# A change to a kernel

A Trainium2 kernel in raw Bass. Each change is traced through the code before it is run; then its result is given, and at the end why.

## The inputs

From the reference program:

~~~python
D_MODEL = 1024
BATCH = 1
SEQ = 512
DEPTH = 2
CHUNK = 64
N_MIXERS = 4
RMS_EPS = 1e-6
A_HEADS = 16
A_HEAD_DIM = D_MODEL // A_HEADS
A_WIDTH = A_HEADS * A_HEAD_DIM
A_LEFT_CHUNKS = 8
A_BAND = (A_LEFT_CHUNKS + 1) * CHUNK
A_MAX_REL = 256
A_REL_SIZE = (CHUNK - 1) + A_MAX_REL + 1
SG_FF = 6 * D_MODEL
SG_HALF = SG_FF // 2
SG_GROUPS = 8
SG_WINDOW = 128
GLA_HEADS = 4
GLA_KEY_WIDTH = D_MODEL // 2
GLA_VALUE_WIDTH = D_MODEL
GLA_DK = GLA_KEY_WIDTH // GLA_HEADS
GLA_DV = GLA_VALUE_WIDTH // GLA_HEADS
GLA_GATE_RANK = 16
GLA_TAU = 16.0
GLA_IN_WIDTH = 2 * GLA_KEY_WIDTH + 2 * GLA_VALUE_WIDTH + GLA_GATE_RANK
SB_HEADS = 16
SB_HEAD_DIM = D_MODEL // SB_HEADS
SB_WIDTH = SB_HEADS * SB_HEAD_DIM
SB_BLOCK = 128
FFN_HIDDEN = 4 * D_MODEL
DEPTH_2 = 1
ATTN_WIDTH = 512
N_HEADS = 8
HEAD_DIM = 64
N_KV_GROUPS = 2
HEADS_PER_GROUP = N_HEADS // N_KV_GROUPS
KV_WIDTH = N_KV_GROUPS * HEAD_DIM
CMP_LEN = 32
CMP_STRIDE = 16
CMP_HIDDEN = 256
SEL_BLOCK = 64
SEL_TOPN = 16
def setup_inputs(seed=0):
    out = dict(first_inputs(seed))
    for name, value in second_inputs(seed + 1).items():
        if name != "x":
            out[name + "_2"] = value
    return out
def setup_inputs(seed=0):
    import zlib
    import numpy as np
    out = dict(_drawn_inputs(seed))
    spreads = {}
    factors = {'norm_mix': 3.529,
     'a_q_gain': 8.0,
     'a_k_gain': 8.0,
     'a_rel_bias': 3.118,
     'b_v_gain': 6.637,
     'b_b_s': 5.618,
     'b_ada_2': 8.0,
     'norm_g_2': 8.0,
     'q_norm_g_2': 8.0,
     'k_cmp_norm_g_2': 21.679,
     'k_slc_norm_g_2': 8.0,
     'k_win_norm_g_2': 8.0,
     'cmp_pos_k_2': 8.0,
     'cmp_pos_v_2': 8.0,
     'cmp_w1_k_2': 6.278,
     'cmp_w2_k_2': 6.613,
     'ssm_a_re_2': 64.0,
     'ssm_a_im_2': 64.0,
     'ssm_log_dt_2': 64.0,
     'ssm_b_re_2': 64.0,
     'ssm_b_im_2': 64.0,
     'ssm_c_re_2': 64.0,
     'ssm_c_im_2': 64.0,
     'glu_w_2': 3.521,
     'glu_b_2': 200.0}
    for name, (base, spread) in spreads.items():
        noise = np.random.default_rng([zlib.crc32(name.encode()), seed]).standard_normal(out[name].shape)
        drawn = base * np.exp(spread * noise) if base else spread * noise
        out[name] = __import__('jax').numpy.asarray(drawn.astype(out[name].dtype))
    for name, factor in factors.items():
        out[name] = (out[name] * factor).astype(out[name].dtype)
    return out
~~~

## The kernel

This version passes the check below. Parts that the changes do not touch are left out, as marked.

~~~python
import concourse.bass as bass
from concourse import mybir
from concourse.alu_op_type import AluOpType as ALU
from contextlib import ExitStack
import math
F32 = mybir.dt.float32
F32R = mybir.dt.float32r
ACT = mybir.ActivationFunctionType
AX = mybir.AxisListType
P = 128
T = 512
D = 1024
KT = D // P
TT = T // P
HT = T // 2
SLAB = 2048
# ... lines 17 to 36 left out
S_HZ = S_HCV + 3
S_HGLU = S_HZ + 3
S_HOUT = S_HGLU + 1
N_SLABS = S_HOUT + 4
H_SLABS = 0, 1, 2, 3, 4, 13, 6, 7, 14, 9, 10, 5, 8, 11, 12, (16, 0), (18, 0), 15, (16, 1), (18, 1)
# ... lines 42 to 48 stand in the diff
A_HEADS, HD = 16, 64
SG_HALF, SG_GROUPS = 3072, 8
H_HEADS, H_GROUPS, N_BR = 8, 2, 3
CMP_N, CMP_PAD = 31, 32
G_ALL, CH, ST, L = 32, 16, 64, 8
# ... lines 54 to 61 left out
def program(nc, I, out, tab_d, tz_d):
    ctx = ExitStack()
    with ctx:
        sems = {}
        def sem(name):
            if name not in sems:
                sems[name] = ctx.enter_context(nc.semaphore(name))
            return sems[name]
        def sb(name, shape, dt=F32):
            return ctx.enter_context(nc.sbuf_tensor(name, shape, dt))
        ARENA = nc.sbuf_base + 31 & ~31
        placed = [0]
        def at(name, offset, shape, dt=F32):
            size = 4 * math.prod(shape[1:])
            assert ARENA + offset + size <= nc.sbuf_usable_end, (name, offset, size)
            return nc.alloc_sbuf_tensor_at(name, shape, dt, offset=ARENA + offset)
# ... lines 78 to 81 left out
        K = 1024
        placed[0] = 109 * K
        xT = seq("xT", [P, KT, T])
        h_hi = seq("h_hi", [P, KT, T], F32R)
        h_lo = seq("h_lo", [P, KT, T], F32R)
        assert placed[0] == 157 * K
        w_raw = seq("w_raw", [P, 2, SLAB])
        w_hi = seq("w_hi", [P, SLAB], F32R), seq("w_hi1", [P, SLAB], F32R)
        w_lo = seq("w_lo", [P, SLAB], F32R), seq("w_lo1", [P, SLAB], F32R)
        mod = seq("mod", [P, N_ADA])
        mod_b = seq("mod_b", [P, N_ADA])
        mod_s = seq("mod_s", [P, 16])
        norm_g = seq("norm_g", [P, 5, KT])
        mod_a = seq("mod_a", [P, KT])
        ident = seq("ident", [P, P])
        ones = seq("ones", [P, P])
        eps = seq("eps", [P, 1])
        rstd = seq("rstd", [P, 32])
        stat = seq("stat", [P, 32])
        aqk_g = seq("aqk_g", [P, 2])
        bv_g = seq("bv_g", [P, SG_HALF // P])
        neg_max = seq("neg_max", [P, 8])
        row_sum = seq("row_sum", [P, 8])
        row_inv = seq("row_inv", [P, 8])
# ... lines 106 to 117 stand in the diff
        relu2 = at("relu2", 36 * K, [P, 2, T])
        a_qT = at("a_qT", 0, [P, A_HEADS // 2, T])
        a_kT = at("a_kT", 16 * K, [P, A_HEADS // 2, T])
        a_v = at("a_v", 32 * K, [P, TT, D])
        a_qn = at("a_qn", 48 * K, [P, 2, TT, 512])
        a_sq = at("a_sq", 64 * K, [P, TT, 512])
        a_o = at("a_o", 76 * K, [P, TT, D])
# ... lines 125 to 235 left out
        ps = [ctx.enter_context(nc.psum_tensor(f"ps{b}", [P, 512], F32)) for b in range(8)]
# ... lines 237 to 243 left out
            def add(self, name, n=1):
                self.at[name] = self.at.get(name, 0) + n
                return self(name)
            def base(self, name):
                return self.at.get(name, 0)
# ... lines 249 to 257 left out
        def ps_of(c):
            return ps[c.base("bank") % 8]
        def wait(eng, name, value):
            if not isinstance(value, int) or value > 0:
                eng.wait_ge(sem(name), value)
        A_WALK = [("p", 0), ("p", 1), ("x", 0), ("p", 2), ("x", 1), ("p", 3), ("x", 2), ("v", 0), ("x", 3)]
        UNITS_A = [(h + par, it) for h in range(0, A_HEADS, 2) for it in range(TT) for par in range(2)]
        UNITS_H = [(i, it, br, g) for i in range(4) for it in range(TT) for br in (1, 2) for g in range(H_GROUPS)]
# ... lines 266 to 277 left out
        U_STEPS = {step: (n // 3, n % 3) for n, step in enumerate((15, 16, 17, 19, 20, 21, 24, 25, 26, 28, 29, 30))}
        CMP_STEPS = {step: (n // 3, n % 3) for n, step in enumerate((6, 9, 13, 23, 27, 31, 35, 38, 41, 46, 50, 57))}
        CMP_ADD = {16 * i + 22: i for i in range(4)}
        ZA_STEP = SIDE_H.starts[1] + 2
        H_USES = sorted([*SIDE_H.starts, KCT_STEP, *U_STEPS, *CMP_STEPS])
        H_READ = len(SIDE_A.starts) + 1 + H_USES.index(SIDE_H.starts[-1]) + 1
        ZA_READ = len(SIDE_A.starts) + 1 + H_USES.index(SIDE_H.starts[1]) + 1
# ... lines 285 to 300 stand in the diff
                    sp.dma_start(w_raw[:, s, :], I["slabs"][i * 2 + s]).then_inc(sem(f"raw_in{s}"), 16)
            for n, slab in enumerate(H_SLABS):
                sp.wait_ge(sem("lo_done"), S_HQ + n - 1)
                if isinstance(slab, int):
                    sp.dma_start(w_raw[:, n % 2, :], I["slabs"][S_HQ + slab]).then_inc(sem(f"raw_in{n % 2}"), 16)
                else:
                    first, half = slab
                    sp.dma_start(w_raw[:, n % 2, :].rearrange("p (s c) -> p s c", s=2),
                                 I["slabs"][S_HQ + first:S_HQ + first + 2, :, D * half:D * half + D].rearrange("s p c -> p s c"))\
                      .then_inc(sem(f"raw_in{n % 2}"), 16)
            for m in range(KT):
                sp.wait_ge(sem("x_final"), m + 1)
                sp.dma_start(out[:, m, :], xT[:, m, :]).then_inc(sem("stored"), 16)
# ... lines 314 to 321 stand in the diff
                for k in range(k0, k1):
# ... lines 323 to 328 stand in the diff
                if h < A_HEADS:
                    if h >= 4:
                        gp.wait_ge(sem("s_done"), 2 * TT * (h // 2 - 1))
                    gp.dma_start(a_bias[:, h % 4, :], I["a_bias"][h]).then_inc(sem(f"bias_in{h % 4}"), 16)
                if h >= 2:
                    ada(16 + ADA_QKV + h - 2, 16 + ADA_QKV + h - 1)
            def s5_tables(layer):
                first = 48 if layer == 0 else 2 * ADA_TILES
# ... lines 337 to 339 left out
                for b in range(2):
                    blk, k = 2 * layer + b, first + 2 * b * per
                    if blk % 2:
                        gp.wait_ge(sem("tab_done"), blk)
                    gp.dma_start(s5_in[:], I["s5_in"][blk]).then_inc(sem("s5_in"), 16)
                    gp.dma_start(dsk[:], I["dsk"][blk]).then_inc(sem("s5_in"), 16)
                    ada(k + (2 if b else 0), k + per + early + 2)
                    gp.wait_ge(sem("ktp_done"), blk + 1)
# ... lines 348 to 351 left out
                    gp.wait_ge(sem("tab_done"), blk + 1)
                    gp.dma_start(tab_d[blk], s5_tab[:]).then_inc(sem("s5_stored"), 16)
                    ada(k + per + middle + 2, k + 2 * per + (0 if b else 2))
            gp.wait_ge(sem("slab_used"), S_FFN0)
            s5_tables(0)
            gp.wait_ge(sem("slab_used"), S_BV)
            gp.wait_ge(sem("s5_stored"), 16 * (L + 1) * 2)
            gp.dma_start(b_ws[:], I["b_ws"]).then_inc(sem("bws_in"), 16)
            gp.dma_start(b_bs[:], I["b_bs"][0:1].to_broadcast([P, SG_GROUPS, P])).then_inc(sem("bws_in"), 16)
            ada(64, 2 * ADA_TILES)
            gp.wait_ge(sem("slab_used"), S_FFN1)
            s5_tables(1)
            gp.wait_ge(sem("ada_used"), N_ADA)
# ... lines 365 to 379 left out
        def _(pe):
            c = Count()
            mm = nc.tensor.matmul
            def bank(full=False):
                wait(pe, "acc_free", c("bank", -7))
                b = ps_of(c)
                c.add("bank")
                return b
            def three(o, w, x, start, stop, weights_move=False):
                for n, (a, b) in enumerate(((0, 0), (0, 1), (1, 0))):
                    l, r = (x[a], w[b]) if weights_move else (w[a], x[b])
                    last = mm(o, l, r, start=start and n == 0, stop=stop and n == 2)
                return last
            def slab_t(x, nk=KT, tiles=2, ready=None, first=True, final=True, after=None, banks=None, n=T):
                s = c.base("slab") % 2
                wait(pe, "lo_done", c("slab", 1))
                for m in range(tiles):
                    b = banks[m] if banks else bank()
                    for k in range(nk):
                        if ready and m == 0:
                            pe.wait_ge(sem(ready[0]), c(ready[1], k + 1))
                        cols = slice((k * tiles + m) * P, (k * tiles + m + 1) * P)
                        last = three(b[:, 0:n], (w_hi[s][:, cols], w_lo[s][:, cols]), (x[0](k), x[1](k)),
                                     first and k == 0, final and k == nk - 1)
                    last.then_inc(sem("slab_used" if m == tiles - 1 else "acc_full"), 1)
# ... lines 405 to 412 left out
            def panel_natural():
                bs = [bank() for _ in range(TT)]
                for half in range(2):
                    s = c.base("slab") % 2
                    wait(pe, "lo_done", c("slab", 1))
                    for t in range(TT):
                        ts = slice(t * P, (t + 1) * P)
                        for kk in range(4):
                            k, cols = 4 * half + kk, slice(kk * 512, (kk + 1) * 512)
# ... lines 422 to 424 left out
                            last.then_inc(sem("slab_used"), 1)
                        elif half:
                            last.then_inc(sem("acc_full"), 1)
                    c.add("slab")
            norm_banks = {}
            def reserve(half):
                norm_banks[half] = c.base("bank") + 1, bank(), bank()
            def sums(half):
# ... lines 433 to 436 left out
                for t in range(2):
                    ts = slice(HT * half + t * P, HT * half + (t + 1) * P)
                    mm(b[:, t:t + 1], acc[:, ts], ones[:, 0:1], start=True, stop=False)
                    last = mm(b[:, t:t + 1], sq7[:, ts], ones[:, 0:1], start=False, stop=True)
                last.then_inc(sem("nsum"), 1)
            def spread(half):
                n, _, b = norm_banks[half]
                pe.wait_ge(sem("acc_free"), n)
                for t in range(2):
                    j = 2 * half + t
                    last = mm(b[:, t * P:(t + 1) * P], rstd[:, j:j + 1].to_broadcast([P, P]), ident[:], start=True, stop=True)
                last.then_inc(sem("nbc"), 1)
                c.add("halves")
# ... lines 450 to 455 left out
            def half_tiles(x, half, ready, beside):
                for j in range(2):
                    s = (c.base("slab") + j) % 2
                    wait(pe, "lo_done", c("slab", 1 + j))
                    for m in range(2):
                        b = bank()
                        for k in range(KT):
                            ready(k)
                            cols, ts = slice((k * 2 + m) * P, (k * 2 + m + 1) * P), slice(HT * half, HT * half + HT)
# ... lines 465 to 467 left out
                        last.then_inc(sem("slab_used" if half and m else "acc_full"), 1)
                if half:
                    c.add("slab", 2)
            def tail(x, ready=None):
# ... lines 472 to 474 left out
                def beside(j, m, k):
                    if (j, m, k) == (0, 0, 7):
                        sums(0)
                    if (j, m, k) == (0, 1, 5):
                        spread(0)
                half_tiles(x, 0, lambda k: None, lambda j, m, k: None)
                reserve(0)
                half_tiles(x, 1, lambda k: None, beside)
            def head():
                def beside(j, m, k):
                    if (j, m, k) == (0, 0, KT - 1):
                        sums(1)
                    if (j, m, k) == (0, 1, 5):
                        spread(1)
                reserve(1)
# ... lines 490 to 498 stand in the diff
                        s = (c.base("slab") + j) % 2
                        wait(pe, "lo_done", c("slab", 1 + j))
                        for t in range(2):
                            ts = slice(HT * half + t * P, HT * half + (t + 1) * P)
                            for kk in range(4):
                                k, cols = 4 * j + kk, slice(kk * 512, (kk + 1) * 512)
                                h_ready(half, k)
                                last = three(bs[t][:], (w_hi[s][:, cols], w_lo[s][:, cols]), (h_hi[:, k, ts], h_lo[:, k, ts]),
                                             k == 0, k == KT - 1, weights_move=True)
                            if half and t:
                                last.then_inc(sem("slab_used"), 1)
# ... lines 510 to 516 stand in the diff
                c.add("slab", 2)
                c.add("norms")
            def transposes(src, signal, parts=P):
                b, col = bank(), 0
                for a in src:
                    w = a.shape[0]
                    last = nc.tensor.transpose(b[0:a.shape[-1], col:col + w], a, ident[0:w, 0:w])
# ... lines 524 to 567 left out
                last.then_inc(sem("slab_used" if u % plan.uses == plan.uses - 1 else "acc_full"), 1)
# ... lines 569 to 585 left out
            def ffn():
                hid = tile_of(hid_hi, hid_lo)
                for q in range(QUARTERS):
# ... lines 589 to 593 left out
                        slab_t(H)
                    if q == QUARTERS - 1:
                        tail(hid, ready=("hid_lo_done", "hid"))
                        s5_stage(15)
                    else:
# ... lines 599 to 618 stand in the diff
                    pe.wait_ge(sem("qn_done"), TT * (p + 1))
                    for b in range(4):
                        transposes([a_qn[:, p % 2, t, b * P:(b + 1) * P] for t in range(TT)], "xp_full")
            pe.wait_ge(sem("acc_free"), c("bank"))
            def score_a(u):
                h, it = u
                r = slice(HD * (h % 2), HD * (h % 2) + HD)
# ... lines 626 to 630 left out
            def pair_a(u, k, sl):
                t, cols = u % TT, slice(k * 256, (k + 1) * 256)
                return (ps[7][:, 0:256], (w_hi[sl][:, cols], w_lo[sl][:, cols]),
# ... lines 634 to 681 left out
            for kind in range(2):
                pe.wait_ge(sem("bl_done"), kind + 1)
                b = bank()
                for half in range(2):
                    s = c.base("slab") % 2
                    wait(pe, "lo_done", c("slab", 1))
                    for k in range(KT):
                        cols, j = slice(k * 256, (k + 1) * 256), 8 * half + k
                        last = three(b[0:2 * CMP_PAD, 0:256], (w_hi[s][:, cols], w_lo[s][:, cols]), (bl_hi[:, j, :], bl_lo[:, j, :]),
                                     j == 0, j == 15, weights_move=True)
                    last.then_inc(sem("slab_used"), 1)
# ... lines 693 to 699 left out
            pe.wait_ge(sem("acc_free"), c("bank"))
# ... lines 701 to 810 left out
                last.then_inc(sem("slab_used" if o % 4 == 3 else "acc_full"), 1)
# ... lines 812 to 840 left out
                last.then_inc(sem("slab_used" if m == 3 else "acc_full"), 1)
            c.add("slab")
            for slot in range(2):
                wait(pe, "lo_done", c("slab", 1))
                for pair in range(2):
                    bs = bank(), bank()
# ... lines 847 to 855 left out
                          .then_inc(sem("slab_used" if (pair, j) == (1, 1) else "acc_full"), 1)
                c.add("slab")
        @block.scalar
        def _(act):
            c = Count()
            A = nc.scalar.activation
            def split():
                n = c.base("split")
                if c.reg is None and n >= N_SLABS:
                    return
                s = n % 2
                act.wait_ge(sem(f"raw_in{s}"), (c("split", -s) if c.reg is None else c("split", -s)) * 8 + 16)
                wait(act, "slab_used", c("split", -1))
                A(w_hi[s][:], w_raw[:, s, :], ACT.Copy).then_inc(sem("hi_done"), 1)
                c.add("split")
            def full(m, tiles=2):
                if m == tiles - 1:
                    act.wait_ge(sem("slab_used"), c("slab", 1))
                else:
                    act.wait_ge(sem("acc_full"), c.add("full"))
# ... lines 876 to 881 left out
                c.add("bank", tiles)
                c.add("slab")
            def natural(use, begun=False):
                if not begun:
                    split()
                c.add("slab")
                natural_end(use)
# ... lines 889 to 893 left out
            def head_natural(use):
                head()
                c.add("slab")
                for t in range(2):
                    use(t, full(t, TT))
                split()
                for t in range(2, TT):
                    use(t, full(t, TT))
                c.add("slab")
            def square(o, half):
                act.wait_ge(sem("acc_free"), c("bank"))
                i = o if half is None else o + 3 * half
                ts = slice(0, T) if half is None else slice(HT * half, HT * half + HT)
# ... lines 907 to 910 left out
                else:
                    wait(act, "nacc", 9 * (c.base("tails") - 1) + i - 2)
                    to = sq_x[:, i % 2, 0:T if half is None else HT]
                A(to, xT[:, o, ts], ACT.Square).then_inc(sem("nsq"), 1)
            def tail():
# ... lines 916 to 924 left out
                for o in range(4, KT):
                    c.add("bank")
                    c.add("full")
                    if o == KT - 1:
                        A(stat[:, 8:9], eps[:], ACT.Sqrt)
                    square(o, 0)
                root(0)
                high_norm(0, split)
                for o in range(4, KT):
                    c.add("bank")
                    c.add("slab" if o % 2 else "full")
# ... lines 936 to 957 stand in the diff
                split()
                root(1)
                high_norm(1)
            def side(plan, s, place):
                if plan.slab(s):
                    split()
                u = plan.copy(s)
                if u is not None:
                    if u % plan.uses == plan.uses - 1:
                        c.add("slab")
                        act.wait_ge(sem("slab_used"), c("slab"))
                    else:
                        act.wait_ge(sem("acc_full"), c.add("full"))
                    o = place(u)
                    A(o, ps[7][:, 0:o.shape[-1]], ACT.Copy).then_inc(sem("side_free"), 1)
            def u_copy(b, part):
                act.wait_ge(sem("u_full"), 3 * b + part + 1)
                if part < 2:
                    o = U[:, :, 64 * part:64 * part + 64].rearrange("n g (j c) -> n j g c", c=CH)
                    A(o, ps[7][0:NCH, :].rearrange("n (j g c) -> n j g c", j=4, g=8), ACT.Copy).then_inc(sem("side_free"), 1)
                else:
                    A(UT[:, GB * b:GB * b + GB, :], ps[7][:].rearrange("p (g n) -> p g n", n=NCH), ACT.Copy).then_inc(sem("side_free"), 1)
            def attention_a(place):
                for s in range(NUA + 3):
# ... lines 982 to 989 left out
                    if s < NUA:
# ... lines 991 to 994 left out
                        A(a_p[:, s % 5, 0:n], a_p[:, s % 5, 0:n], ACT.Exp, bias=neg_max[:, s % 8:s % 8 + 1], scale=-1.0,
                          accum_out=row_sum[:, s % 8:s % 8 + 1]).then_inc(sem("p_ready"), 1)
# ... lines 997 to 1020 left out
            def ffn():
                for q in range(QUARTERS):
                    if q == 0:
                        head()
                        for g in range(8):
# ... lines 1026 to 1031 left out
                            A(relu[:, g % 2, 0:HT], b[:, 0:HT], ACT.Relu).then_inc(sem("relu_done"), 1)
# ... lines 1033 to 1055 left out
                            skip_t()
            def high_half(g, behind):
                ts = slice(HT * (g // 4), HT * (g // 4) + HT)
                act.wait_ge(sem("acc_free"), c("bank", -behind))
                A(hid_hi[:, g % 4, ts], relu2[:, g % 2, 0:HT], ACT.Copy).then_inc(sem("hid_hi_done"), 1)
# ... lines 1061 to 1083 stand in the diff
                        wait(act, "a_red", p)
                        act.wait_ge(sem("acc_free"), c("bank"))
                        A(a_sq[:, t, :], a_qn[:, p % 2, t, :], ACT.Square).then_inc(sem("a_sq_done"), 1)
                    natural(square_a, p == 0)
                    act.wait_ge(sem("a_red"), p + 1)
                    A(rstd[:], stat[:], ACT.Sqrt, bias=eps[:], scale=1.0 / HD).then_inc(sem("a_std"), 1)
                elif kind == "v":
                    natural(None)
# ... lines 1092 to 1094 left out
            for i in range(KT):
                act.wait_ge(sem("xo_full"), i + 1)
                A(h_hi[:, i, :], ps_of(c)[:], ACT.Copy).then_inc(sem("xo_hi"), 1)
# ... lines 1098 to 1105 left out
            A(stat[:, 0:TT], stat[:, 0:TT], ACT.Sqrt, bias=eps[:], scale=1.0 / SG_HALF).then_inc(sem("v_std"), 1)
            for ch in range(CHUNKS):
                for s in range(4):
                    split()
                    for m in range(2):
                        b = full(m)
                        wait(act, "acc_free", c("bank", -1))
                        A(b_u[:], b[:], ACT.Gelu).then_inc(sem("bu_done"), 1)
                        c.add("bank")
                        act.wait_ge(sem("acc_free"), c("bank"))
# ... lines 1116 to 1156 left out
            for s in range(NUH + 3):
# ... lines 1158 to 1179 left out
                if s < NUH:
# ... lines 1181 to 1184 left out
                    A(h_p[:, s % 5, 0:n], h_p[:, s % 5, 0:n], ACT.Exp, bias=neg_max[:, s % 8:s % 8 + 1], scale=-1.0,
                      accum_out=row_sum[:, s % 8:s % 8 + 1]).then_inc(sem("hp_ready"), 1)
# ... lines 1187 to 1217 left out
                    act.wait_ge(sem("acc_free"), c("bank", -2))
# ... lines 1219 to 1224 left out
        def _(dve):
            c = Count()
            V = nc.vector
            tt, ts_, stt, cp = V.tensor_tensor, V.tensor_scalar, V.scalar_tensor_tensor, V.tensor_copy
            def step(ins, *more):
                for i in (ins, *more):
                    i.then_inc(sem("dve_step"), 1)
                    c.add("step")
                dve.wait_ge(sem("dve_step"), c("step"))
            def split():
                n = c.base("split")
                if c.reg is None and n >= N_SLABS:
                    return
                s = n % 2
                dve.wait_ge(sem("hi_done"), c("split", 1))
                tt(w_lo[s][:], w_raw[:, s, :], w_hi[s][:].bitcast(F32), ALU.subtract).then_inc(sem("lo_done"), 1)
                c.add("split")
            def full(m, tiles=2):
                if m == tiles - 1:
                    dve.wait_ge(sem("slab_used"), c("slab", 1))
                else:
                    dve.wait_ge(sem("acc_full"), c.add("full"))
                b = ps_of(c)
                c.add("bank")
                return b
            def free(ins, n=1):
                ins.then_inc(sem("acc_free"), n)
            def freed():
                dve.wait_ge(sem("acc_free"), c("bank"))
# ... lines 1254 to 1265 stand in the diff
            ada_base = [0]
            def ada_put():
                n, first = c.base("ada") - ada_base[0], c("ada", ada_base[0] - c.base("ada"))
                dve.wait_ge(sem("ada_used"), c("ada"))
                tt(mod[:, bass.ds(first, n)], mod_s[:, 0:n], mod_b[:, bass.ds(first, n)], ALU.add).then_inc(sem("mod_done"), 1)
                c.add("mod")
                dve.wait_ge(sem("mod_done"), c("mod"))
                ada_base[0] = c.base("ada")
# ... lines 1274 to 1282 left out
            def add_square(o, half=None):
                n, i = c.base("tails") - 1, o + 3 * (half or 0)
                ts = slice(0, T) if half is None else slice(HT * half, HT * half + HT)
                dve.wait_ge(sem("nsq"), 12 * n + 1 + o + 4 * (half or 0))
                wait(dve, "nacc", 9 * n + i - 1)
                tt(acc[:, ts], acc[:, ts], sq_x[:, i % 2, 0:T if half is None else HT], ALU.add).then_inc(sem("nacc"), 1)
            def residual_half(g, o, half):
                b = full(o % 2 if half else 0)
                ts = slice(HT * half, HT * half + HT)
# ... lines 1292 to 1294 left out
            def tail(g, extra=lambda s: None):
# ... lines 1296 to 1308 left out
                for o in range(4, KT):
                    residual_half(g, o, 0)
                    add_square(o - 1, 0 if o > 4 else None)
                    if o == 5:
                        scales()
                invert(0)
                apply(0, split)
                for o in range(4, KT):
                    residual_half(g, o, 1)
                    if o > 4:
                        add_square(o - 1, 1)
            SHIFT = 0, 24, 48, 72, 96
            def scales():
                i = c.base("tails")
# ... lines 1323 to 1341 stand in the diff
                            free(ins)
# ... lines 1343 to 1349 stand in the diff
            def head():
                split()
                invert(1)
                apply(1)
            def natural(use, tiles=0, begun=False):
                if not begun:
                    split()
                c.add("slab")
                ada(tiles, 0)
                natural_end(use)
# ... lines 1360 to 1364 left out
            def head_natural(use):
                head()
                c.add("slab")
                for t in range(2):
                    use(t, full(t, TT))
                split()
                for t in range(2, TT):
                    use(t, full(t, TT))
                c.add("slab")
            def ffn(g, layer):
                per, slots = ADA_FFN[layer]
                for q in range(QUARTERS):
                    def beside(s):
# ... lines 1378 to 1422 left out
            def low_half(o):
                ts = slice(HT * (o // 4), HT * (o // 4) + HT)
# ... lines 1425 to 1531 left out
            def s5_stage(s):
# ... lines 1533 to 1547 left out
                elif s == 7:
                    h_cos()
                elif s == 8:
                    chunk_angles(32)
                elif s == 9:
# ... lines 1553 to 1575 stand in the diff
                    step(V.reciprocal(stat[:], rstd[:]))
                    for t in range(TT):
                        q = a_qn[:, p % 2, t, :].rearrange("p (h d) -> p h d", d=HD)
                        tt(q, q, stat[:, 8 * t:8 * t + 8].unsqueeze(2).to_broadcast([P, 8, HD]), ALU.mult).then_inc(sem("qn_done"), 1)
                elif kind == "v":
                    natural(lambda t, b: free(cp(a_v[:, t, p * 512:(p + 1) * 512], b[:])), 4)
                else:
                    for i in range(4):
                        dve.wait_ge(sem("xp_full"), 4 * p + i + 1)
                        o = (a_qT if p < 2 else a_kT)[:, 4 * (p % 2) + i, :]
                        free(ts_(o, ps_of(c)[:], aqk_g[:, p // 2:p // 2 + 1], HD ** -0.5 if p < 2 else 1.0, ALU.mult, ALU.mult))
                        c.add("bank")
            ada_put()
# ... lines 1589 to 1629 left out
            for p in range(6):
# ... lines 1631 to 1633 left out
                def sq(t, b):
                    dve.wait_ge(sem("bv_done"), TT * p + t + 1)
                    v = b_v[:, t, p * 512:(p + 1) * 512]
                    free(V.tensor_tensor_reduce(out=b[:], in0=v, in1=v, scale=1.0, scalar=0.0, op0=ALU.mult, op1=ALU.add,
                                                accum_out=vss[:, t, p:p + 1]))
# ... lines 1639 to 1775 left out
                dve.wait_ge(sem("slab_used"), c("slab", 1))
# ... lines 1777 to 1960 left out
    def natural(w):
        K, N = w.shape
        return w.reshape(K // 512, 4, 128, N // 512, 512).transpose(3, 0, 2, 1, 4).reshape(-1, 128, SLAB)
    def transposed(w):
        K, N = w.shape
# ... lines 1966 to 1976 left out
    cols = np.cumsum([0, 512] + [128] * 6 + [512, 24, 512, 512])
# ... lines 1978 to 1984 left out
    slabs = np.concatenate([natural(a_in[:, :2560]), transposed(a_in[:, 2560:]), transposed(a["a_w_out"][0])] + ffn(0)
                           + [natural(b_in[:, SG_HALF:])] + b_slabs + ffn(1)
                           + [natural(heads(q, 64)), natural(np.concatenate([ksl, kwn, vsl, vwn], 1)),
                              transposed(np.concatenate([kcr, vcr], 1)), za[:1]] + down(a["cmp_w1_k_2"][0], 2) + [za[1:]]
                           + down(a["cmp_w1_v_2"][0], 2) + [transposed(z_s), transposed(u), glu, transposed(w_out)])
    assert slabs.shape == (N_SLABS, 128, SLAB), slabs.shape
    col = lambda v: v.reshape(-1, 128).T
    ada = lambda m: m.T.reshape(-1, 128, D)
    A = {"slabs": slabs, "ada": np.concatenate([ada(a["ada_w"][0]), ada(a["ada_w"][1]), ada(a["w_ada_2"][0])]),
         "xT": a["x"][0].T.reshape(KT, 128, T).transpose(1, 0, 2), "ident": np.eye(128),
         "norm_g": np.stack([col(a["norm_mix"][0]), col(a["norm_ffn"][0]), col(a["norm_mix"][1]), col(a["norm_ffn"][1]),
                             col(a["norm_g_2"][0])], 1),
         "mod_b": np.concatenate([col(a["ada_b"][0]), col(a["ada_b"][1]), col(a["b_ada_2"][0])], 1),
         "aqk_g": np.stack([np.tile(a["a_q_gain"][0], 2), np.tile(a["a_k_gain"][0], 2)], 1),
         "bv_g": col(a["b_v_gain"][0]), "c": np.concatenate([a["c"], a["c_2"]])}
    p, y = np.arange(128)[:, None], np.arange(T)[None, :]
    bias = a["a_rel_bias"][0][:, np.clip(p - y + 384, -63, 256) + 63]
# ... lines 2002 to 2023 left out
    half = np.repeat([-1.0, 1.0], 64)
# ... lines 2025 to 2036 left out
    arrays, I = {}, {}
# ... lines 2038 to 2040 left out
        I[name] = nc.dram_tensor(f"in_{name}", v.shape, F32, kind="ExternalInput").ap()
# ... lines 2042 to 2048 left out
~~~

## The check

Each version is built for the chip and then run in the instruction-level simulator with its race detector on. The run must end, and the outputs must be finite and agree with the reference within bounds. A version can fail by a data race, a semaphore race, a deadlock, NaN or inf, wrong values, a read of memory that it has not written, or a refusal by the build. The simulator fills memory that was never written with NaN and refuses most reads of bytes that still belong to an earlier tile. The race detector takes semaphore waits and drains, with what follows from them, as order. Queue order serves between TensorE's matmuls and transposes, except in the row-tile case below; on another engine it does not order a compute instruction's write after an earlier compute instruction's read, whatever the distance. It also counts as data races, when nothing orders them, two engines on one PSUM bank and 32-partition quadrant, reads included; two matmuls from different row tiles of one tiling mode into one bank and quadrant; and two Pool instructions in which different Q7 cores both read or both write the same 16 partitions, the cores being counted from each operand's start partition. A wait on an engine's compute instruction covers its earlier compute instructions. Most reads of SBUF or PSUM bytes last written under another tensor's name are refused, padding included.

## Change 1, to the kernel above

~~~diff
--- before.py
+++ after.py
@@ -42,7 +42,7 @@
 ADA_TILES = 48
 ADA2_TILES = 24
 N_ADA = 2 * ADA_TILES + ADA2_TILES
-ADA_FIRST = 12
+ADA_FIRST = 16
 ADA_QKV = 16
 ADA_FFN = (4, (0, 2, 4, 5)), (6, (0, 1, 2, 3, 4, 5))
 ADA_BV = 0, 4, 4, 5, 4, 4
@@ -106,12 +106,13 @@
         vss = seq("vss", [P, TT, 6])
         ada_raw = at("ada_raw", 93 * K, [P, 2, D])
         cond = at("cond", 101 * K, [P, 2, D])
-        ada_first = at("ada_first", 44 * K, [P, ADA_FIRST, D])
+        ada_first = [at(f"ada_first{k}", (44 + 8 * k if k < 6 else 8 * (k - 6)) * K, [P, 2, D]) for k in range(KT)]
+        pre0 = at("pre0", 16 * K, [P, KT // 2, T])
         sq7 = at("sq7", 36 * K, [P, T])
         acc = at("acc", 38 * K, [P, T])
         sq_x = at("sq_x", 40 * K, [P, 2, T])
-        PRE_AT = 16 * K, 48 * K, 70 * K, 101 * K, 70 * K
-        pre = [at(f"pre{n}", o, [P, KT // 2, HT]) for n, o in enumerate(PRE_AT)]
+        PRE_AT = 48 * K, 70 * K, 101 * K, 70 * K
+        pre = [at(f"pre{n + 1}", o, [P, KT // 2, HT]) for n, o in enumerate(PRE_AT)]
         hid_hi = at("hid_hi", 0, [P, KT, T], F32R)
         hid_lo = at("hid_lo", 16 * K, [P, KT, T], F32R)
         relu = at("relu", 32 * K, [P, 2, T])
@@ -285,16 +286,15 @@
         SIDE_ALL = len(SIDE_A.starts) + 1 + len(H_USES)
         @block.sync
         def _(sp):
-            q = ADA_FIRST // 4
-            for i in range(4):
-                sp.dma_start(ada_first[:, q * i:q * (i + 1), :], I["ada"][q * i:q * (i + 1)].rearrange("k p d -> p k d"))\
-                  .then_inc(sem(f"first_in{i}"), 16)
-                if i == 1:
-                    for name, tile in (("xT", xT), ("ident", ident), ("norm_g", norm_g), ("mod_b", mod_b), ("aqk_g", aqk_g),
-                                       ("bv_g", bv_g)):
-                        sp.dma_start(tile[:], I[name]).then_inc(sem("consts_in"), 16)
-            for s in range(2):
-                sp.dma_start(w_raw[:, s, :], I["slabs"][s]).then_inc(sem(f"raw_in{s}"), 16)
+            for i in range(KT // 2):
+                sp.dma_start(xT[:, 2 * i:2 * i + 2, :], I["xT"][:, 2 * i:2 * i + 2, :]).then_inc(sem(f"x_in{i}"), 16)
+            for name, tile in (("ident", ident), ("norm_g", norm_g), ("mod_b", mod_b), ("aqk_g", aqk_g), ("bv_g", bv_g)):
+                sp.dma_start(tile[:], I[name]).then_inc(sem("consts_in"), 16)
+            for k in range(KT):
+                for part in range(2):
+                    sp.dma_start(ada_first[k][:, part, :], I["ada"][KT * part + k]).then_inc(sem(f"pair_in{k}"), 16)
+                if k in (1, 3):
+                    sp.dma_start(w_raw[:, k // 2, :], I["slabs"][k // 2]).then_inc(sem(f"raw_in{k // 2}"), 16)
             with sp.Fori(1, S_HQ // 2) as i:
                 for s in range(2):
                     sp.wait_ge(sem("lo_done"), i * 2 + (s - 1))
@@ -314,8 +314,7 @@
             sp.wait_ge(sem("stored"), 16 * KT)
         @block.gpsimd
         def _(gp):
-            for s in range(2):
-                gp.dma_start(cond[:, s, :], I["c"][s:s + 1, :].to_broadcast([P, D])).then_inc(sem("c_in"), 16)
+            gp.dma_start(cond[:, 0, :], I["c"][0:1, :].to_broadcast([P, D])).then_inc(sem("c_in0"), 16)
             gp.memset(ones[:], 1.0).then_inc(sem("ones_set"), 1)
             gp.memset(eps[:], EPS).then_inc(sem("ones_set"), 1)
             def ada(k0, k1):
@@ -323,6 +322,8 @@
                     if k >= ADA_FIRST + 2:
                         gp.wait_ge(sem("ada_used"), k - 1)
                     gp.dma_start(ada_raw[:, k % 2, :], I["ada"][k]).then_inc(sem(f"ada_in{k % 2}"), 16)
+            gp.wait_ge(sem("pair_in7"), 32)
+            gp.dma_start(cond[:, 1, :], I["c"][1:2, :].to_broadcast([P, D])).then_inc(sem("c_in1"), 16)
             ada(ADA_FIRST, 16 + ADA_QKV)
             gp.wait_ge(sem("acc_free"), 4 + 4 * len(A_WALK))
             for h in range(A_HEADS + 2):
@@ -490,9 +491,8 @@
                 half_tiles(H, 0, lambda k: h_ready(0, k), beside)
                 half_tiles(H, 1, lambda k: h_ready(1, k), lambda j, m, k: None)
                 c.add("norms")
-            def head_natural(beside=True):
-                if beside:
-                    reserve(1)
+            def head_natural():
+                reserve(1)
                 for half in range(2):
                     bs = [bank(), bank()]
                     for j in range(2):
@@ -510,7 +510,7 @@
                             elif j:
                                 last.then_inc(sem("acc_full"), 1)
                             if half == 0 and j == 0:
-                                if t == 0 and beside:
+                                if t == 0:
                                     sums(1)
                                 if t == 1:
                                     spread(1)
@@ -599,20 +599,41 @@
                         for s in range(4):
                             s5_stage(8 * (q % 2) + 4 + s)
                             slab_t(hid, ready=("hid_lo_done", "hid") if s == 0 else None)
-            pe.wait_ge(sem("consts_in"), 96)
+            def first_norm():
+                b_sum, b = bank(), bank()
+                c.add("bank", 2)
+                for k in range(KT):
+                    pe.wait_ge(sem("nsq0"), k + 1)
+                    for t in range(TT):
+                        last = mm(b_sum[:, t:t + 1], sq_x[:, k % 2, t * P:(t + 1) * P], ones[:, 0:1],
+                                  start=k == 0 and t == 0, stop=k == KT - 1, skip_group_check=True)
+                    last.then_inc(sem("nsum0"), 1)
+                pe.wait_ge(sem("acc_free"), 1)
+                for t in range(TT):
+                    last = mm(b[:, t * P:(t + 1) * P], rstd[:, t:t + 1].to_broadcast([P, P]), ident[:], start=True, stop=True)
+                last.then_inc(sem("nbc0"), 1)
+            def first_panel():
+                bs = [bank() for _ in range(TT)]
+                for k in range(KT):
+                    s = k // 4
+                    if k % 4 == 0:
+                        wait(pe, "lo_done", s + 1)
+                    pe.wait_ge(sem("nlo0"), k + 1)
+                    for t in range(TT):
+                        ts, cols = slice(t * P, (t + 1) * P), slice(k % 4 * 512, (k % 4 + 1) * 512)
+                        last = three(bs[t][:], (w_hi[s][:, cols], w_lo[s][:, cols]), (h_hi[:, k, ts], h_lo[:, k, ts]),
+                                     k == 0, k == KT - 1, weights_move=True)
+                        if k == KT - 1 and t < TT - 1:
+                            last.then_inc(sem("acc_full"), 1)
+                    if k % 4 == 3:
+                        last.then_inc(sem("slab_used"), 1)
+                c.add("slab", 2)
+            pe.wait_ge(sem("consts_in"), 80)
             pe.wait_ge(sem("ones_set"), 2)
-            sum0 = bank(), bank()
-            norm_banks[0], norm_banks[1] = (1, sum0[0], bank()), (2, sum0[1], bank())
-            for k in range(KT):
-                pe.wait_ge(sem("nsq0"), k + 1)
-                for t in range(TT):
-                    last = mm(norm_banks[t // 2][1][:, t % 2:t % 2 + 1], sq_x[:, k % 2, t * P:(t + 1) * P], ones[:, 0:1],
-                              start=k == 0 and t % 2 == 0, stop=k == KT - 1, skip_group_check=True)
-                last.then_inc(sem("nsum0"), 1)
-            spread(0)
+            first_norm()
             for kind, p in A_WALK:
                 if kind == "p" and p == 0:
-                    head_natural(False)
+                    first_panel()
                 elif kind != "x":
                     panel_natural()
                 else:
@@ -936,22 +957,19 @@
                     square(o, 1)
             def root(half):
                 b = ps_of(c)
-                c.add("bank", 2 if c.base("tails") else 1)
-                if c.base("tails"):
-                    act.wait_ge(sem("nsum"), 2 * c.base("tails") - 1 + half)
-                else:
-                    act.wait_ge(sem("nsum0"), KT)
+                c.add("bank", 2)
+                act.wait_ge(sem("nsum"), 2 * c.base("tails") - 1 + half)
                 A(stat[:, 2 * half:2 * half + 2], b[:, 0:2], ACT.Sqrt, bias=eps[:], scale=1.0 / D).then_inc(sem("nstd"), 1)
             SHIFT = 0, 24, 48, 72, 96
             def high_norm(half, work=None):
                 i = c.base("tails")
-                n, ts = 2 * i + half, slice(HT * half, HT * half + HT)
+                n, ts = 2 * (i - 1) + half, slice(HT * half, HT * half + HT)
                 for k in range(KT):
                     if k < KT - 1:
                         act.wait_ge(sem("npre"), (KT - 1) * n + k + 1)
                     else:
                         act.wait_ge(sem("acc_free"), c("bank"))
-                    A(h_hi[:, k, ts], pre[i][:, k % 4, :], ACT.Identity, bias=mod[:, SHIFT[i] + k:SHIFT[i] + k + 1]).then_inc(sem("nhi"), 1)
+                    A(h_hi[:, k, ts], pre[i - 1][:, k % 4, :], ACT.Identity, bias=mod[:, SHIFT[i] + k:SHIFT[i] + k + 1]).then_inc(sem("nhi"), 1)
                     if work and k == 3:
                         work()
             def head():
@@ -1061,23 +1079,30 @@
             def high(g, behind):
                 act.wait_ge(sem("acc_free"), c("bank", -behind))
                 A(hid_hi[:, g, :], relu2[:, g % 2, :], ACT.Copy).then_inc(sem("hid_hi_done"), 1)
-            act.wait_ge(sem("c_in"), 32)
-            for s in range(2):
-                A(cond[:, s, :], cond[:, s, :], ACT.Silu).then_inc(sem("cond_done"), 1)
-            act.wait_ge(sem("consts_in"), 96)
+            def silu(which):
+                act.wait_ge(sem(f"c_in{which}"), 16)
+                A(cond[:, which, :], cond[:, which, :], ACT.Silu).then_inc(sem("cond_done"), 1)
+            def first_high(k):
+                act.wait_ge(sem("npre0"), k + 1)
+                A(h_hi[:, k, :], pre0[:, k % 4, :], ACT.Identity, bias=mod[:, k:k + 1]).then_inc(sem("nhi0"), 1)
+            silu(0)
+            act.wait_ge(sem("consts_in"), 80)
             act.wait_ge(sem("ones_set"), 2)
+            A(stat[:, 8:9], eps[:], ACT.Sqrt)
             for k in range(KT):
+                act.wait_ge(sem(f"x_in{k // 2}"), 16)
                 if k >= 2:
                     act.wait_ge(sem("nsum0"), k - 1)
                 A(sq_x[:, k % 2, :], xT[:, k, :], ACT.Square).then_inc(sem("nsq0"), 1)
+            act.wait_ge(sem("nsum0"), KT)
+            A(stat[:, 0:TT], ps_of(c)[:, 0:TT], ACT.Sqrt, bias=eps[:], scale=1.0 / D).then_inc(sem("nstd0"), 1)
+            c.add("bank", 4)
             split()
-            split()
-            root(0)
-            root(1)
-            c.add("bank")
-            high_norm(0)
-            c.add("bank")
-            high_norm(1)
+            for k in range(KT):
+                first_high(k)
+                if k == 1:
+                    split()
+            silu(1)
             for kind, p in A_WALK:
                 if kind == "p":
                     def square_a(t, b):
@@ -1254,12 +1279,8 @@
             def ada(n, which):
                 for _ in range(n):
                     o, s = c.base("ada") - ada_base[0], c.base("ada") % 2
-                    first = c.reg is None and c.base("ada") < ADA_FIRST
-                    if first:
-                        dve.wait_ge(sem(f"first_in{c.base('ada') * 4 // ADA_FIRST}"), 16)
-                    else:
-                        dve.wait_ge(sem(f"ada_in{s}"), c("ada", -s - ADA_FIRST) * 8 + 16)
-                    w = ada_first[:, c.base("ada"), :] if first else ada_raw[:, s, :]
+                    dve.wait_ge(sem(f"ada_in{s}"), c("ada", -s - ADA_FIRST) * 8 + 16)
+                    w = ada_raw[:, s, :]
                     V.tensor_tensor_reduce(out=w, in0=w, in1=cond[:, which, :], scale=1.0, scalar=0.0, op0=ALU.mult, op1=ALU.add,
                                            accum_out=mod_s[:, o:o + 1]).then_inc(sem("ada_used"), 1)
                     c.add("ada")
@@ -1323,19 +1344,19 @@
                 step(stt(mod_a[:], mod[:, SHIFT[i] + 8:SHIFT[i] + 16], 1.0, norm_g[:, i, :], ALU.add, ALU.mult))
             def invert(half):
                 r = slice(2 * half, 2 * half + 2)
-                dve.wait_ge(sem("nstd"), 2 * c.base("tails") + half + 1)
+                dve.wait_ge(sem("nstd"), 2 * c.base("tails") + half - 1)
                 free(V.reciprocal(rstd[:, r], stat[:, r]))
                 c.add("bank")
             def apply(half, work=None):
                 i = c.base("tails")
-                n, ts, sh = 2 * i + half, slice(HT * half, HT * half + HT), SHIFT[i]
+                n, ts, sh = 2 * (i - 1) + half, slice(HT * half, HT * half + HT), SHIFT[i]
                 dve.wait_ge(sem("nbc"), n + 1)
                 b = ps_of(c)
                 c.add("bank")
                 for k in range(KT + 2):
                     if k < KT:
                         wait(dve, "nlo", KT * n + k - 3)
-                        ins = stt(pre[i][:, k % 4, :], xT[:, k, ts], mod_a[:, k:k + 1], b[:, 0:HT], ALU.mult, ALU.mult)
+                        ins = stt(pre[i - 1][:, k % 4, :], xT[:, k, ts], mod_a[:, k:k + 1], b[:, 0:HT], ALU.mult, ALU.mult)
                         if k < KT - 1:
                             ins.then_inc(sem("npre"), 1)
                         else:
@@ -1343,7 +1364,7 @@
                     if k >= 2:
                         o = k - 2
                         dve.wait_ge(sem("nhi"), KT * n + o + 1)
-                        stt(h_lo[:, o, ts], pre[i][:, o % 4, :], mod[:, sh + o:sh + o + 1], h_hi[:, o, ts].bitcast(F32), ALU.add, ALU.subtract)\
+                        stt(h_lo[:, o, ts], pre[i - 1][:, o % 4, :], mod[:, sh + o:sh + o + 1], h_hi[:, o, ts].bitcast(F32), ALU.add, ALU.subtract)\
                             .then_inc(sem("nlo"), 1)
                     if work and k == 5:
                         work()
@@ -1553,23 +1574,70 @@
                     k_rows()
                 elif s == 10:
                     h_sin()
+            def first_pair(k):
+                dve.wait_ge(sem(f"pair_in{k}"), 32)
+                for part in range(2):
+                    w, o = ada_first[k][:, part, :], KT * part + k
+                    V.tensor_tensor_reduce(out=w, in0=w, in1=cond[:, 0, :], scale=1.0, scalar=0.0, op0=ALU.mult, op1=ALU.add,
+                                           accum_out=mod_s[:, o:o + 1]).then_inc(sem("ada_used"), 1)
+                c.add("ada", 2)
+            def first_scales(k0, k1):
+                two = lambda a: a[:, 0:16].rearrange("p (a k) -> p a k", k=KT)[:, :, k0:k1]
+                dve.wait_ge(sem("ada_used"), c("ada"))
+                step(tt(two(mod), two(mod_s), two(mod_b), ALU.add))
+                step(stt(mod_a[:, k0:k1], mod[:, KT + k0:KT + k1], 1.0, norm_g[:, 0, k0:k1], ALU.add, ALU.mult))
+            def first_pre(k):
+                if k >= 4:
+                    dve.wait_ge(sem("nlo0"), k - 3)
+                stt(pre0[:, k % 4, :], xT[:, k, :], mod_a[:, k:k + 1], ps[1][:], ALU.mult, ALU.mult).then_inc(sem("npre0"), 1)
+            def first_low(k):
+                dve.wait_ge(sem("nhi0"), k + 1)
+                stt(h_lo[:, k, :], pre0[:, k % 4, :], mod[:, k:k + 1], h_hi[:, k, :].bitcast(F32), ALU.add, ALU.subtract)\
+                    .then_inc(sem("nlo0"), 1)
+            dve.wait_ge(sem("consts_in"), 80)
+            dve.wait_ge(sem("ones_set"), 2)
+            for i in range(KT // 2):
+                dve.wait_ge(sem(f"x_in{i}"), 16)
+            dve.wait_ge(sem("nstd0"), 1)
+            free(V.reciprocal(rstd[:, 0:TT], stat[:, 0:TT]))
+            dve.wait_ge(sem("cond_done"), 1)
+            first_pair(0)
+            first_pair(1)
+            first_scales(0, 2)
+            dve.wait_ge(sem("nbc0"), 1)
+            first_pre(0)
+            first_pre(1)
+            split()
+            first_low(0)
+            first_low(1)
+            first_pair(2)
+            first_pair(3)
+            first_scales(2, 4)
+            for k in (2, 3):
+                first_pre(k)
+            for k in (2, 3):
+                first_low(k)
+            split()
+            first_pair(4)
+            first_pair(5)
+            first_scales(4, 6)
+            for k in (4, 5):
+                first_pre(k)
+            for k in (4, 5):
+                first_low(k)
+            for k in (6, 7):
+                first_pair(k)
+                first_scales(k, k + 1)
+                first_pre(k)
+                first_low(k)
+            dve.wait_ge(sem("nlo0"), KT)
+            free(V.engine_nop(), 3)
+            c.add("bank", 4)
+            ada_base[0] = c.base("ada")
             dve.wait_ge(sem("cond_done"), 2)
-            ada(14, 0)
-            dve.wait_ge(sem("consts_in"), 96)
-            dve.wait_ge(sem("ones_set"), 2)
-            split()
-            ada(1, 0)
-            split()
-            ada(1, 0)
-            ada_put()
-            scales()
-            invert(0)
-            invert(1)
-            apply(0)
-            apply(1)
             for kind, p in A_WALK:
                 if kind == "p":
-                    natural(lambda t, b: free(cp(a_qn[:, p % 2, t, :], b[:])), 3, p == 0)
+                    natural(lambda t, b: free(cp(a_qn[:, p % 2, t, :], b[:])), 4 if p else 0, p == 0)
                     dve.wait_ge(sem("a_sq_done"), TT * (p + 1))
                     V.tensor_reduce(stat[:], a_sq[:].rearrange("p t (h d) -> p (t h) d", d=HD), AX.X, ALU.add).then_inc(sem("a_red"), 1)
                     dve.wait_ge(sem("a_std"), p + 1)
~~~

### Trace

1. Diff, in order.
 - Constants: `ADA_FIRST` goes from 12 to 16.
 - Buffers: `ada_first` becomes eight [P,2,D] tiles, `pre0` becomes [P,4,T] at 16K, and `pre` keeps four entries.
 - Sync: xT goes in four pieces (`x_in0..3`), five constants on `consts_in`, pairs on `pair_in{k}`, and slabs 0 and 1 are issued in between.
 - Pool: `cond` is split over `c_in0` and `c_in1`, the second after `pair_in7`.
 - PE: `head_natural` loses its flag. `first_norm` (ps[0], ps[1]) and `first_panel` are new.
 - ACT: root and `high_norm` are rebased by one norm. `silu`, `first_high` and a new prologue appear.
 - DVE: `ada`, `invert` and `apply` are rebased. `first_pair/scales/pre/low` and an `engine_nop` with 3 increments are new. `natural` takes 4 tiles, or 0 at p=0.

2. Do the new buffers overlap? A [P,2,D] tile is 8K. For k=0..5 they lie at 44K, 52K, ... 84K and end at 92K; for k=6,7 they lie at 0 and 8K, ending at 16K. `pre0` is 4*512*4 = 8K, at 16K–24K. `sq_x` is 40K–44K, `ada_raw` 93K–101K, `cond` 101K–109K, xT from 109K. No two printed live tiles meet.

3. Do later tiles overwrite the prologue's bytes unordered? `a_qn` (48K) and `a_qT` (0) are written by DVE. Their earlier users are the in-place reductions, each followed by `dve.wait_ge(sem("ada_used"), c("ada"))` in `first_scales`. `a_sq` (64K) is written by ACT after `acc_free` reaches its bank count, which DVE raises after that wait. `a_kT` lies over `pre0`; its last readers precede `nlo0` = 8, which DVE awaits. `a_v` covers `sq_x`, read by PE before `nbc0`, also awaited. All ordered.

4. Input semaphores. `pair_in{k}` takes two DMAs, 32 in all, and only 32 is awaited, so a partial count cannot pass. `consts_in` is 5*16 = 80 and every wait says 80. For xT, both ACT and DVE wait `x_in`. `raw_in0` and `raw_in1` get 16 each; `split` waits 0*8+16 and (1-1)*8+16, both 16. The `k in (1, 3)` branch gives slabs 0 and 1.

5. First sums. PE waits `nsq0` k+1, then writes ps[0] columns 0..3. Only k=0, t=0 has start. Does a start-less column accumulate stale data? The Trainium skill on PSUM says the first-flag clears the bits over the whole bank on the written quadrants, so columns 1..3 overwrite at k=0 and add afterwards. No further start occurs, so no partial sum is lost. ACT reuses a `sq_x` slot at k=2 after `nsum0` 1, and at k=7 after 6. Closed.

6. Root and spread. ACT reads ps[0] after `nsum0` 8 and raises `nstd0`; DVE inverts into rstd[0:4] and frees 1; PE waits `acc_free` 1 and writes ps[1]. Each transposed column block receives rstd of its own tokens. Each block is a single complete matmul, so a later start clearing bits costs nothing. DVE reads ps[1] after `nbc0`. ACT's dummy write to stat[:,8:9] precedes `nstd0`, so DVE's later whole-stat reduction follows it. The reduction also follows DVE's own earlier stat read, through `acc_free`, PE and `nbc0`.

7. Adaptive values. `first_pair(k)` fetches tiles k and 8+k, landing in mod_s columns k and 8+k. The view `(a k)` over 16 columns with k0:k1 selects shift and scale columns together. `step` waits for the adds before `mod_a` is formed, and again afterwards. ACT's bias `mod[:, k]` is read after `npre0` k+1, later than that step. Writes for the next k0:k1 touch other columns.

8. `pre0` ring. k=0..3 use fresh slots. first_pre(4) waits `nlo0` 1, whose producer awaited `nhi0` 1, so both readers of slot 0 are done. first_pre(7) waits `nlo0` 4. `first_low` follows the write through `npre0` to ACT to `nhi0`.

9. Can it deadlock? DVE: pre 0,1, then split (`hi_done` 1). ACT splits before first_high(0), so this is met. ACT's second split follows first_high(1) and needs only `raw_in1`; DVE's second split comes after low 3. ACT's first_high(2) waits `npre0` 3, which DVE reaches after low(1), needing only `nhi0` 2. The tail runs k=6,7 singly and ACT follows. `silu(1)` needs `c_in1`, which needs only the Pool's wait on DMAs. PE's k=4 needs `lo_done` 2, issued after low 3. No cycle.

10. `first_panel` counts: `slab_used` at k=3 and 7 gives 2; `acc_full` at k=7, t=0..2 gives 3. The removed form gave 2 (half 1, t=1, j=0,1) and 3. Banks 4..7 take waits of at most 0. The next panel takes ps[0] at `acc_free` 1 and ps[1] at 2, and 2 comes only with the nop, after `nlo0` 8. Totals are 1+3 = 4, as ACT and DVE `c.add("bank", 4)` and the Pool's 4+36 expect.

11. `engine_nop` as the carrier of an increment: does it fire before ps[1] is read? DVE first waits `nlo0` 8, which follows first_pre(7) through `nhi0`, so the order does not rest on the nop's queue position. The Trainium skill on VectorE says an ENGINE_NOP reaches the engine.

12. Streamed ada tiles. At ada=16, s=0, the wait is 16; at 17, s=1, 16; at 18, 32. Pool k=18 waits `ada_used` 17, after tile 16 is used. The walk has p0 with 0, three p with 4 and one v with 4: 16, so `ada_put` covers 16..31 with mod_s offsets 0..15, matching `16 + ADA_QKV`.

13. Rebased norms. At the first tail (tails=1): `nsum` 1 and 2, `nstd` 1 and 2, `nbc` 1 and 2, `npre` from 0, `nhi` and `nlo` from 0. All producers now start there, since the first norm uses its own names. PE's `norms` counter is no longer advanced by the first panel, which agrees. `pre[i - 1]` with i=1..4 indexes 0..3 at the same addresses. The bodies of `sums` and `h_ready` are left out; whether either uses `halves`, which now starts two lower, cannot be seen.

14. Weighing: no printed step yields a fault. The riskiest new access is PE's reuse of ps[1] after DVE's last broadcast read, closed by `dve.wait_ge(sem("nlo0"), KT)` before the nop's three increments. The remaining doubt is the hidden use of `halves`. The forecast is that the version passes.

Verdict before the run: it passes the check (chance of passing: 83 in 100).

### Result

The version passed the check.

## Why change 1 passed

A near version failed with a semaphore race:

~~~text
SemaphoreRace: Pool (I-334) increments semaphore 118:c_in from 16 to 32 and is not ordered after Activation (I-10604)'s wait for it >= 16, which can be met by Pool (I-330) (incremented it to 16) and also by this update: on hardware the wait may pass after either.
~~~

From that version to this one:

~~~diff
--- before.py
+++ after.py
@@ -315,5 +315,5 @@
         @block.gpsimd
         def _(gp):
-            gp.dma_start(cond[:, 0, :], I["c"][0:1, :].to_broadcast([P, D])).then_inc(sem("c_in"), 16)
+            gp.dma_start(cond[:, 0, :], I["c"][0:1, :].to_broadcast([P, D])).then_inc(sem("c_in0"), 16)
             gp.memset(ones[:], 1.0).then_inc(sem("ones_set"), 1)
             gp.memset(eps[:], EPS).then_inc(sem("ones_set"), 1)
@@ -324,5 +324,5 @@
                     gp.dma_start(ada_raw[:, k % 2, :], I["ada"][k]).then_inc(sem(f"ada_in{k % 2}"), 16)
             gp.wait_ge(sem("pair_in7"), 32)
-            gp.dma_start(cond[:, 1, :], I["c"][1:2, :].to_broadcast([P, D])).then_inc(sem("c_in"), 16)
+            gp.dma_start(cond[:, 1, :], I["c"][1:2, :].to_broadcast([P, D])).then_inc(sem("c_in1"), 16)
             ada(ADA_FIRST, 16 + ADA_QKV)
             gp.wait_ge(sem("acc_free"), 4 + 4 * len(A_WALK))
@@ -602,4 +602,5 @@
             def first_norm():
                 b_sum, b = bank(), bank()
+                c.add("bank", 2)
                 for k in range(KT):
                     pe.wait_ge(sem("nsq0"), k + 1)
@@ -1080,5 +1081,5 @@
                 A(hid_hi[:, g, :], relu2[:, g % 2, :], ACT.Copy).then_inc(sem("hid_hi_done"), 1)
             def silu(which):
-                act.wait_ge(sem("c_in"), 16 * which + 16)
+                act.wait_ge(sem(f"c_in{which}"), 16)
                 A(cond[:, which, :], cond[:, which, :], ACT.Silu).then_inc(sem("cond_done"), 1)
             def first_high(k):
@@ -1096,5 +1097,5 @@
             act.wait_ge(sem("nsum0"), KT)
             A(stat[:, 0:TT], ps_of(c)[:, 0:TT], ACT.Sqrt, bias=eps[:], scale=1.0 / D).then_inc(sem("nstd0"), 1)
-            c.add("bank", 2)
+            c.add("bank", 4)
             split()
             for k in range(KT):
@@ -1631,8 +1632,7 @@
                 first_low(k)
             dve.wait_ge(sem("nlo0"), KT)
-            free(V.engine_nop())
-            c.add("bank", 2)
+            free(V.engine_nop(), 3)
+            c.add("bank", 4)
             ada_base[0] = c.base("ada")
-            c.add("mod")
             dve.wait_ge(sem("cond_done"), 2)
             for kind, p in A_WALK:
~~~

The place most easily broken is the split of the `cond` load. Pool now issues the row 0 copy at once and the row 1 copy only after `gp.wait_ge(sem("pair_in7"), 32)`, while Activation needs row 0 alone first. The wait on `pair_in7` orders Pool after SP's pair loads, not after Activation's wait or the row 0 copy's increment, so nothing printed puts the second increment behind either.

In the near version both copies raised `c_in`, and `silu` waited `16 * which + 16`. The message names exactly this: Pool (I-334) raises `c_in` from 16 to 32, unordered after Activation (I-10604)'s wait for 16, which I-330 or this update can meet. The wait for 16 is that of `silu(0)`.

The passing version uses `c_in0` and `c_in1`, with `act.wait_ge(sem(f"c_in{which}"), 16)`. Each semaphore receives one DMA's 16, so only that DMA can meet the wait. The rule is in the message; the Trainium skill on DMA gives the hazard behind it: with two DMAs in flight on one semaphore, early engine completions of one can fill the count for the other. Wrong data on a chip from the near version: not run.

The two other prologue input counts that several copies raise are awaited only at their full total: 32 on `pair_in{k}`, 80 on `consts_in`.

The trace in hindsight. No single step decided it. Recounted: `consts_in` 5*16 = 80, `acc_free` 1+3 = 4, PE waits -3 to 0 for banks 4 to 7, and 0+4+4+4+4 = 16 streamed tiles.

The gap is `c_in0` and `c_in1`: step 1 lists the split, step 9 uses `c_in1` only against deadlock, and step 4, on input semaphores, does not test them. The place the near version failed was therefore not closed. Step 14 named the reuse of ps[1] as riskiest, which its quoted wait does close.

Step 13 left `sums` and `h_ready` open as unprinted; the pass settles that doubt for the simulator.

To carry over. When one load is split into copies that are awaited separately, check whether they share a semaphore: a wait for the first copy's count is unsafe if the second copy's increment is ordered neither after that wait nor after the first copy's increment.
